# A change to a kernel

A Trainium2 kernel in Tile. Each change is traced through the code before it is run; then its result is given, and at the end why.

## The inputs

From the reference program:

~~~python
D_MODEL = 2048
BATCH = 1
SEQ = 256
DEPTH = 1
D_FF = 5632
GLA_HEADS = 4
GLA_DK = 128
GLA_DV = 256
GLA_CHUNK = 64
GLA_GATE_RANK = 16
GLA_GATE_NORMALIZER = 16.0
MOBA_HEADS = 8
MOBA_HEAD_DIM = 128
MOBA_BLOCK = 256
MOBA_TOPK = 3
MOBA_QUERY_CHUNK = 16
ALIBI_MAX_BIAS = 8.0
NORM_EPS = 1e-6
GLA_QK_WIDTH = GLA_HEADS * GLA_DK
GLA_V_WIDTH = GLA_HEADS * GLA_DV
MOBA_WIDTH = MOBA_HEADS * MOBA_HEAD_DIM
MIX_WIDTH = GLA_V_WIDTH + MOBA_WIDTH
IN_SIZES = (GLA_QK_WIDTH, GLA_QK_WIDTH, GLA_V_WIDTH, GLA_V_WIDTH, GLA_GATE_RANK, MOBA_WIDTH, MOBA_WIDTH, MOBA_WIDTH)
IN_WIDTH = 2 * GLA_QK_WIDTH + 2 * GLA_V_WIDTH + GLA_GATE_RANK + 3 * MOBA_WIDTH
kernel_name = "hybrid_gla_moba_macaron_layer"
_drawn_inputs = setup_inputs
def setup_inputs(seed: int = 0) -> dict:
    key = jax.random.key(seed)
    ks = jax.random.split(key, 18)
    L = DEPTH
    def normal(k, shape, fan_in):
        return jax.random.normal(k, shape, jnp.float32) * (fan_in ** -0.5)
    def gain(k, shape):
        return 1.0 + 0.05 * jax.random.normal(k, shape, jnp.float32)
    return {
        "x": jax.random.normal(ks[0], (BATCH, SEQ, D_MODEL), jnp.float32),
        "ffn1_pre_norm": gain(ks[1], (L, D_MODEL)),
        "ffn1_w_gate": normal(ks[2], (L, D_MODEL, D_FF), D_MODEL),
        "ffn1_w_up": normal(ks[3], (L, D_MODEL, D_FF), D_MODEL),
        "ffn1_w_down": normal(ks[4], (L, D_FF, D_MODEL), D_FF),
        "ffn1_post_norm": gain(ks[5], (L, D_MODEL)),
        "mix_pre_norm": gain(ks[6], (L, D_MODEL)),
        "w_in": normal(ks[7], (L, D_MODEL, IN_WIDTH), D_MODEL),
        "gla_w_decay_up": normal(ks[8], (L, GLA_GATE_RANK, GLA_QK_WIDTH), GLA_GATE_RANK),
        "gla_b_decay": 0.05 * jax.random.normal(ks[9], (L, GLA_QK_WIDTH), jnp.float32),
        "gla_out_norm": gain(ks[10], (L, GLA_DV)),
        "w_out": normal(ks[11], (L, MIX_WIDTH, D_MODEL), MIX_WIDTH),
        "mix_post_norm": gain(ks[12], (L, D_MODEL)),
        "ffn2_pre_norm": gain(ks[13], (L, D_MODEL)),
        "ffn2_w_gate": normal(ks[14], (L, D_MODEL, D_FF), D_MODEL),
        "ffn2_w_up": normal(ks[15], (L, D_MODEL, D_FF), D_MODEL),
        "ffn2_w_down": normal(ks[16], (L, D_FF, D_MODEL), D_FF),
        "ffn2_post_norm": gain(ks[17], (L, D_MODEL)),
    }
def setup_inputs(seed=0):
    import zlib
    import numpy as np
    out = dict(_drawn_inputs(seed))
    spreads = {}
    factors = {'gla_b_decay': 4.357, 'ffn2_post_norm': 3.577}
    for name, (base, spread) in spreads.items():
        noise = np.random.default_rng([zlib.crc32(name.encode()), seed]).standard_normal(out[name].shape)
        drawn = base * np.exp(spread * noise) if base else spread * noise
        out[name] = jnp.asarray(drawn.astype(out[name].dtype))
    for name, factor in factors.items():
        out[name] = (out[name] * factor).astype(out[name].dtype)
    return out
~~~

## The kernel

This version passes the check below. Lines that stand in the diff are not repeated here, as marked.

~~~python
from collections import deque
from contextlib import ExitStack
import numpy as np
import concourse.bass as bass
import concourse.tile as tile
from concourse import mybir
# ... lines 7 to 13 stand in the diff
PSUM = bass.MemoryType.PSUM
P = 128
D = 2048
KT = D // P
# ... lines 18 to 23 stand in the diff
CH = 64
RANK = 16
GATE_NORM = 16.0
# ... lines 27 to 71 stand in the diff
        n = src.shape[-1]
        raw = ring.tile([P, 1024], F32, name="raw", bufs=4)
        w = n // cuts
        for c in range(0, n, w):
            SY.dma_start(raw[:, c:c + w], src[:, c:c + w])
        hi = ring.tile([P, 1024], F32R, name="whi")
        lo = ring.tile([P, 1024], F32R, name="wlo")
        if n == 1024:
            for c in range(0, n, w):
                c = slice(c, c + w)
                A.activation(hi[:, c], raw[:, c], AF.Copy)
                V.tensor_tensor(lo[:, c], raw[:, c], hi[:, c].bitcast(F32), ALU.subtract)
            ready.append((hi, lo))
        else:
            r = raw[:, :n].rearrange("p (h k c) -> p h k c", h=2, c=RANK)
            for half, both in enumerate((hi, lo)):
                nc.gpsimd.memset(both.bitcast(F32), 0.0)
                v = both.rearrange("p (k c) -> p k c", c=P)
                h_, l_ = v[:, :, 0:RANK], v[:, :, RANK:2 * RANK]
# ... lines 91 to 105 stand in the diff
            try:
                return next(side[0])
            except StopIteration:
                side.popleft()
    def idle(n):
        for _ in range(n):
            yield
    def flush():
        while side:
            step()
    def warm(x):
        A.activation(small.tile([P, 1], F32, name="warm"), x, AF.Sqrt)
# ... lines 118 to 356 stand in the diff
            return mp.tile([P, HG, S], F32, name=name, tag="lv", bufs=3)
        def long(name):
            return mp.tile([P, HG, S], F32, name=name, tag="long", bufs=1)
        def flat(x, b):
            return x.rearrange("p h s -> p (h s)").rearrange("p (n b) -> p n b", b=b)
        def block_t(name, scale, act=None, every=None):
# ... lines 363 to 369 stand in the diff
            q = quad(name)
            ts = [tmp.tile([P, 2, S], F32, name="bt") for _ in range(2)]
            for t, p in zip(ts, p2):
                total(t, p, tmp)
            side.append(scaled(q, ts, scale, act))
            return q
# ... lines 376 to 409 stand in the diff
        G = long("G")
# ... lines 411 to 417 stand in the diff
                T.matmul(pz[:, t], gl[:, t * P:(t + 1) * P], wu, start=True, stop=True)
            z, e = tok(lvl("z")), tok(lvl("e"))
            V.tensor_tensor(z, pz, bd[:, None, :].to_broadcast([P, NT, HG * DK]), ALU.add)
            A.activation(e, z, AF.Abs)
            A.activation(e, e, AF.Exp, scale=-1.0)
            A.activation(e, e, AF.Ln, bias=1.0)
            V.scalar_tensor_tensor(z, z, 0.0, e, op0=ALU.min, op1=ALU.subtract)
            yield from idle(IZ)
            pg = pt().rearrange("p a b -> p (a b)").rearrange("p (h s) -> p h s", h=HG)
            for hd in range(HG):
                for t in range(NT):
                    T.matmul(pg[:, hd, t * P:(t + 1) * P], z[:, t, hd * DK:(hd + 1) * DK], cum, start=True, stop=True)
            A.activation(G, pg, AF.Copy)
        side.append(decays())
        gk = block_t("gk", 1.0)
        st = [mp.tile([P, HG, P], F32, name="st%d" % i) for i in range(3)]
        def decayed(s, dd):
            A.activation(dd, dd, AF.Exp)
            for half, src in enumerate((gk, gq)):
                c = slice(half * s, (half + 1) * s)
                V.tensor_tensor(flat(dd, 2 * s)[:, :, c], flat(src, 2 * s)[:, :, c], flat(dd, 2 * s)[:, :, c], ALU.mult)
            return dd
        def own():
            p = pt()
            pv = p.rearrange("p t (h c) -> p t h c", h=HG)
            for t in range(NT):
                c = slice(t * P, (t + 1) * P)
                for hd in range(HG):
                    T.matmul(pv[:, t, hd], gk[:, hd, c], gq[:, hd, c], start=True, stop=True)
            for t in range(NT):
                V.tensor_tensor(st[t], pv[:, t], ident[:, None, :].to_broadcast([P, HG, P]), ALU.mult)
        def level(s):
            dd = lvl("dd")
            gb, db = flat(G, 2 * s), flat(dd, 2 * s)
            ref = gb[:, :, s - 1:s].to_broadcast([P, HG * S // (2 * s), s])
            if s < CH:
                V.tensor_tensor(db[:, :, s:], gb[:, :, s:], ref, ALU.subtract)
            else:
                V.tensor_copy(db[:, :, s:], gb[:, :, s:])
            V.tensor_tensor(db[:, :, :s], ref, gb[:, :, :s], ALU.subtract)
            return decayed(s, dd)
        def level_scores(i, s, m):
            p = pt()
            half = P // 2
            for t in range(NT):
                c = slice(t * P, (t + 1) * P)
                for hd in range(HG):
                    q = m[:, hd, c].rearrange("p (n b) -> p n b", b=2 * s)[:, :, s:]
                    T.matmul(p[:, t, hd * half:(hd + 1) * half], m[:, hd, c], q, start=True, stop=True)
            mk = ms[:, i, :].bitcast(mybir.dt.int32).rearrange("p (n b) -> p n b", b=2 * s)[:, :, s:]
            n = P // (2 * s)
            for t in range(NT):
                V.copy_predicated(st[t].rearrange("p h (n b) -> p h n b", b=2 * s)[:, :, :, s:],
                                  mk[:, None].to_broadcast([P, HG, n, s]),
                                  p[:, t, 0:HG * half].rearrange("p (h n b) -> p h n b", h=HG, b=s))
        def cross():
            dd = lvl("dd")
            c = [slice(i * CH, (i + 1) * CH) for i in range(4)]
            def last(i):
                return G[:, :, (i + 1) * CH - 1:(i + 1) * CH].to_broadcast([P, HG, CH])
            V.tensor_tensor(dd[:, :, c[0]], last(0), G[:, :, c[0]], ALU.subtract)
            V.tensor_tensor(dd[:, :, c[0]], dd[:, :, c[0]], last(1), ALU.add)
            V.tensor_tensor(dd[:, :, c[1]], last(1), G[:, :, c[1]], ALU.subtract)
            V.tensor_copy(dd[:, :, c[2]], G[:, :, c[2]])
            V.tensor_tensor(dd[:, :, c[3]], G[:, :, c[3]], last(2), ALU.add)
            return decayed(P, dd)
        def cross_scores(m):
            p = pt()[:, 0].rearrange("p (h c) -> p h c", h=HG)
            for hd in range(HG):
                T.matmul(p[:, hd], m[:, hd, 0:P], m[:, hd, P:S], start=True, stop=True)
            A.activation(st[2], p, AF.Copy)
        def gla_scores():
            m = level(LEVELS[0])
            yield from idle(2)
            own()
            for i, s in enumerate(LEVELS):
                m2 = level(LEVELS[i + 1]) if i + 1 < len(LEVELS) else cross()
                level_scores(i, s, m)
                m = m2
                yield from idle(2)
            cross_scores(m)
        def gla_out(j):
            p = pt()
            for a in range(2):
                for e_ in range(2):
                    c = slice(a * DV + e_ * P, a * DV + (e_ + 1) * P)
                    o = p[:, a, e_ * S:(e_ + 1) * S]
                    hd = 2 * j + a
                    T.matmul(o[:, 0:P], gv[j][:, 0, c], st[0][:, hd], start=True, stop=True)
                    T.matmul(o[:, P:S], gv[j][:, 0, c], st[2][:, hd], start=True, stop=False)
                    T.matmul(o[:, P:S], gv[j][:, 1, c], st[1][:, hd], start=False, stop=True)
            go.append(lvl("go"))
            o = go[j]
            A.activation(o, p.rearrange("p a (e s) -> p (a e) s", e=2), AF.Copy)
            yield from idle(2)
            sq = []
# ... lines 514 to 522 stand in the diff
            p = pt()
            lg = tmp.tile([P, 2, 384], F32, name="lg")
            lgs.append(lg)
            for a in range(2):
                T.matmul(p[:, a, 0:128], q[:, h0 % 4 + a, 0:P], k[:, h0 % 4 + a, 0:P], start=True, stop=True)
                T.matmul(p[:, a, 128:384], q[:, h0 % 4 + a, P:S], k[:, h0 % 4 + a, 0:S], start=True, stop=True)
                V.scalar_tensor_tensor(lg[:, a], bias, 2.0 ** -(h0 + a + 1), p[:, a, 0:384], op0=ALU.mult, op1=ALU.add)
            yield from idle(2)
            sm = tmp.tile([P, 2, 2, 2], F32, name="sm")
            qs = (slice(0, 128), slice(128, 384))
            for t in range(NT):
                V.tensor_reduce(sm[:, 0, t, :], lg[:, :, qs[t]], AX.X, ALU.max, negate=True)
            for a in range(2):
                for t in range(NT):
                    A.activation(lg[:, a, qs[t]], lg[:, a, qs[t]], AF.Exp, bias=sm[:, 0, t, a:a + 1],
                                 accum_out=sm[:, 1, t, a:a + 1])
            V.reciprocal(sm[:, 1], sm[:, 1])
            for a in range(2):
                for t in range(NT):
                    V.tensor_scalar(lg[:, a, qs[t]], lg[:, a, qs[t]], sm[:, 1, t, a:a + 1], None, op0=ALU.mult)
            yield from idle(2)
        def moba_out(lgs, i, v, o, h0):
            lg = lgs[i]
            p = pt()
            for a in range(2):
                for j in range(3):
                    T.transpose(p[:, a, j * P:(j + 1) * P], lg[:, a, j * P:(j + 1) * P], ident)
            w = tmp.tile([P, 2, 384], F32, name="pw", bufs=1)
            A.activation(w, p[:, :, 0:384], AF.Copy)
            yield from idle(2)
            p = pt()
            for a in range(2):
                c = slice((h0 % 4 + a) * HD, (h0 % 4 + a + 1) * HD)
                T.matmul(p[:, a, 0:S], v[:, 0, c], w[:, a, 0:S], start=True, stop=False)
                T.matmul(p[:, a, P:S], v[:, 1, c], w[:, a, S:384], start=False, stop=True)
# ... lines 558 to 565 stand in the diff
        for half in range(2):
            h0 = 4 * half
            mq = block_t("mq", HD ** -0.5)
            mk = block_t("mk", 1.0)
# ... lines 570 to 576 stand in the diff
        def whole(kt, src):
            A.activation(xh[:, kt, 0:S], src, AF.Copy)
            V.tensor_tensor(xh[:, kt, S:], src, xh[:, kt, 0:S].bitcast(F32), ALU.subtract)
        def moba_rows(hc):
            if hc >= 4:
                for kt in (2 * hc - 8, 2 * hc - 7):
                    whole(kt, mo[kt // 4][:, kt % 4])
        g = block_t("g", 1.0, AF.Silu)
        flush()
        V.tensor_tensor(go[0], go[0], g, ALU.mult)
        g = block_t("g", 1.0, AF.Silu, moba_rows)
        flush()
# ... lines 589 to 623 stand in the diff
    c[:, 0:128] = np.eye(P)
    c[:, 128:256] = 1.0
    same = (i[:, None] // CH) == (i[None, :] // CH)
    c[:, 256:384] = np.where((i[:, None] <= i[None, :]) & same, 1.0 / GATE_NORM, 0.0)
    c[:, 384:512] = np.where(i[None, :] <= i[:, None], i[None, :] - i[:, None], NEG)
    c[:, 512:640] = i[None, :] - i[:, None] - P
    c[:, 640:768] = c[:, 384:512]
    m = np.zeros((P, NL, P), np.float32)
    for n, s in enumerate(LEVELS):
        j, q = i[:, None], i[None, :]
        m[:, n] = (j // (2 * s) == q // (2 * s)) & (j % (2 * s) < s) & (q % (2 * s) >= s)
    m[:, NL - 1] = np.eye(P)
    return c, m
def _lay_out(x, ffn1_pre_norm, ffn1_w_gate, ffn1_w_up, ffn1_w_down, ffn1_post_norm, mix_pre_norm, w_in,
             gla_w_decay_up, gla_b_decay, gla_out_norm, w_out, mix_post_norm, ffn2_pre_norm, ffn2_w_gate,
# ... lines 639 to 676 stand in the diff
~~~

## The check

Each version is built for the chip and then run in the instruction-level simulator with its race detector on. The run must end, and the outputs must be finite and agree with the reference within bounds. A version can fail by a data race, a semaphore race, a deadlock, NaN or inf, wrong values, a read of memory that it has not written, or a refusal by the build. The simulator fills memory that was never written with NaN and refuses most reads of bytes that still belong to an earlier tile. Tile gives a tile its slot at its first write; tiles of one tag take their slots in the order in which the code first writes them, while other ready work may be reordered; a deadlock over slots is found when the kernel is built.

## Change 1, to the kernel above

~~~diff
--- before.py
+++ after.py
@@ -7,7 +7,6 @@
 from concourse._compat import with_exitstack
 F32 = mybir.dt.float32
 F32R = mybir.dt.float32r
-BF16 = mybir.dt.bfloat16
 AF = mybir.ActivationFunctionType
 ALU = mybir.AluOpType
 AX = mybir.AxisListType
@@ -18,6 +17,7 @@
 S = 256
 NT = S // P
 FF = 5632
+NB = FF // 512
 EPS = 1e-6
 HG, DK, DV = 4, 128, 256
 HM, HD = 8, 128
@@ -27,45 +27,43 @@
 LEVELS = (1, 2, 4, 8, 16, 32, 64)
 NL = len(LEVELS) + 1
 NEG = -1.0e30
-GROUPS = (2, 4, 4, 4, 4, 4)
-AHEAD = 5
-HOLD = 0
-LAG = 6
+RING = 7
+LEAD = 4
 IZ = 5
+DOWN_FFN = ((0, 8), (8, 16), (16, 24), (24, 32), (32, 42), (42, 44))
+DOWN_MIX = ((0, 14), (14, 16))
 @with_exitstack
-def layer(ctx, tc, xT, wn, cst, msk, bdec, wup, wglr, gu1, dn1a, dn1b, win, wo_a, wo_b, gu2, dn2a, dn2b, out):
+def layer(ctx, tc, xT, x, wn, wpo, cst, msk, bdec, wup, wglr, gu1, dn1, win, wo, gu2, dn2, out):
     nc = tc.nc
     V, A, T, SY = nc.vector, nc.scalar, nc.tensor, nc.sync
     const = ctx.enter_context(tc.tile_pool(name="const", bufs=1))
-    ring = ctx.enter_context(tc.tile_pool(name="ring", bufs=6))
+    ring = ctx.enter_context(tc.tile_pool(name="ring", bufs=RING))
     big = ctx.enter_context(tc.tile_pool(name="big", bufs=1))
     small = ctx.enter_context(tc.tile_pool(name="small", bufs=2))
     ps = ctx.enter_context(tc.tile_pool(name="ps", bufs=4, space=PSUM))
     order = []
-    def plan_ffn(gu, dna, dnb):
-        ff0 = [sum(GROUPS[:i]) for i in range(len(GROUPS) + 1)]
-        def up(g):
-            order.extend(gu[i] for i in range(ff0[g] * 8, ff0[g + 1] * 8))
-        def down(g):
-            if g == len(GROUPS) - 1:
-                order.extend(dnb[i] for i in range(KT))
-            else:
-                for m in range(4):
-                    order.extend(dna[hc * 4 + m] for hc in range(ff0[g], ff0[g + 1]))
-        up(0)
-        for g in range(1, len(GROUPS)):
-            up(g)
-            down(g - 1)
-        down(len(GROUPS) - 1)
-    plan_ffn(gu1, dn1a, dn1b)
-    order.extend(win[i] for i in range(8))
+    def plan_down(w, groups):
+        n = w.shape[0] // 4
+        for a, b in groups:
+            for m in range(4):
+                order.extend(w[m * n + i] for i in range(a // 2, b // 2))
+    def plan_ffn(gu, dn):
+        def up(*blocks):
+            for b in blocks:
+                order.extend(gu[i] for i in range(b * 16, b * 16 + 16))
+        up(0, 1, 2, 3)
+        for g in range(4):
+            plan_down(dn, DOWN_FFN[g:g + 1])
+            up(*((4, 5), (6, 7), (8, 9), (10,))[g])
+        plan_down(dn, DOWN_FFN[4:])
+    plan_ffn(gu1, dn1)
+    order.extend(win[i] for i in range(24))
     order.append(wglr)
-    order.extend(win[i] for i in range(8, 96))
-    order.extend(wo_a[i] for i in range(8))
-    order.extend(wo_b[i] for i in range(24))
-    plan_ffn(gu2, dn2a, dn2b)
+    order.extend(win[i] for i in range(24, 96))
+    plan_down(wo, DOWN_MIX)
+    plan_ffn(gu2, dn2)
     ready = []
-    used = [0]
+    used, freed = [0], [0]
     def prep(cuts=1):
         i = len(ready)
         src = order[i]
@@ -91,15 +89,18 @@
                 A.activation(h_, r[:, half], AF.Copy)
                 V.tensor_tensor(l_, r[:, half], h_.bitcast(F32), ALU.subtract)
             ready.append((hi, lo))
-    def ahead(n):
-        while len(ready) < min(len(order), used[0] + n):
+    def ahead():
+        while len(ready) < min(len(order), freed[0] + RING):
             prep()
-    def take(n=AHEAD):
+    def take():
         i = used[0]
         used[0] += 1
-        ahead(max(n, 1 - len(ready) + i))
+        ahead()
         got, ready[i] = ready[i], None
         return got
+    def done():
+        freed[0] += 1
+        ahead()
     side = deque()
     def step():
         while side:
@@ -118,239 +119,267 @@
     eps = const.tile([P, 1], F32, name="eps")
     V.memset(eps, EPS)
     warm(eps)
-    wns = const.tile([P, 98], F32, name="wns")
+    wns = const.tile([P, 50], F32, name="wns")
     SY.dma_start(wns, wn)
-    h = big.tile([P, KT, S], F32, name="h")
+    wpre = [wns[:, i * KT:(i + 1) * KT] for i in range(3)]
+    wgla = wns[:, 48:50]
+    h = big.tile([P, NT, D], F32, name="h")
     xh = big.tile([P, KT, 2 * S], F32R, name="xh")
-    for k in range(0, KT, 2):
-        SY.dma_start(h[:, k:k + 2, :], xT[:, k:k + 2, :])
-        if k in (0, 2, 4, 6, 10):
-            prep(2 if k == 0 else 1)
+    f = big.tile([P, 4, NT, 512], F32, name="f")
+    junk = small.tile([P, 512], F32, name="junk", bufs=1)
     cs = const.tile([P, 256], F32, name="cs")
-    SY.dma_start(cs, cst[:, 0:256])
     ident, ones = cs[:, 0:128], cs[:, 128:256]
-    wpost = const.tile([P, 2, KT], F32, name="wpost")
-    V.tensor_scalar_mul(wpost[:, 0], wns[:, 16:32], 0.5)
-    V.tensor_scalar_mul(wpost[:, 1], wns[:, 80:96], 0.5)
     cm = const.tile([P, 512], F32, name="cm")
     ms = const.tile([P, NL, P], F32, name="ms")
     bd = const.tile([P, HG * DK], F32, name="bd")
     wu = const.tile([2 * RANK, HG * DK], F32, name="wu")
     cum, bias = cm[:, 0:128], cm[:, 128:512]
+    wpost = const.tile([P, 4, 512], F32, name="wpost")
     def mixer_constants():
         SY.dma_start(cm, cst[:, 256:768])
         SY.dma_start(ms, msk)
         SY.dma_start(bd, bass.AP(tensor=bdec.tensor, offset=bdec.offset, ap=[[0, P], [1, HG * DK]]))
         SY.dma_start(wu, wup)
+    def post_weight(i, scale):
+        SY.dma_start(wpost, bass.AP(tensor=wpo.tensor, offset=wpo.offset + i * D, ap=[[0, P], [1, D]]))
+        if scale != 1.0:
+            A.activation(wpost, wpost, AF.Copy, scale=scale)
     def pt():
         return ps.tile([P, 2, 512], F32, name="pt")
+    def refined(root, v):
+        w = root.shape[-1]
+        t = lambda name: small.tile([P, w], F32, name=name + str(w), bufs=4)
+        r0, a, rc = t("rs_r"), t("rs_a"), t("rs_c")
+        V.reciprocal(r0, root)
+        V.tensor_tensor(a, r0, r0, ALU.mult)
+        V.tensor_tensor(a, a, v, ALU.mult)
+        V.scalar_tensor_tensor(rc, a, 1.5, r0, op0=ALU.add, op1=ALU.mult)
+        return rc
+    def rstd_tok(parts, n):
+        t = lambda name: small.tile([P, 1], F32, name=name, bufs=4)
+        ss, s, v = t("rt_q"), t("rt_s"), t("rt_v")
+        V.tensor_reduce(ss, parts, AX.X, ALU.add)
+        A.activation(s, ss, AF.Sqrt, bias=eps, scale=1.0 / n)
+        V.tensor_scalar(v, ss, -0.5 / n, -0.5 * EPS, op0=ALU.mult, op1=ALU.add)
+        return refined(s, v)
+    def row_of(cols):
+        p = pt()
+        row = p[:, 0, 0:len(cols) * P]
+        for j, c in enumerate(cols):
+            T.matmul(row[:, j * P:(j + 1) * P], c.to_broadcast([P, P]), ident, start=True, stop=True)
+        return row
     def rstd(groups, n):
         w = len(groups) * NT
         p = pt()
-        col = p[:, :, 0:w // 2]
+        col = p[:, 0, 0:w]
         for j in range(w):
             parts = groups[j // NT]
             c = slice(j % NT * P, (j % NT + 1) * P)
             for i, q in enumerate(parts):
-                T.matmul(p[:, j % 2, j // 2:j // 2 + 1], q[:, c], ones[:, 0:1], start=i == 0, stop=i == len(parts) - 1)
-        def t(name):
-            return small.tile([P, 2, w // 2], F32, name=name + str(w))
-        s, v, r0, a, rc = (t(x) for x in ("rs_s", "rs_v", "rs_r", "rs_a", "rs_c"))
-        root = A.activation(s, col, AF.Sqrt, bias=eps, scale=1.0 / n)
+                T.matmul(p[:, 0, j:j + 1], q[:, c], ones[:, 0:1], start=i == 0, stop=i == len(parts) - 1)
+        s = small.tile([P, w], F32, name="rs_s")
+        v = small.tile([P, w], F32, name="rs_v")
+        A.activation(s, col, AF.Sqrt, bias=eps, scale=1.0 / n)
         V.tensor_scalar(v, col, -0.5 / n, -0.5 * EPS, op0=ALU.mult, op1=ALU.add)
-        V.reciprocal(r0, s)
-        V.tensor_tensor(a, r0, r0, ALU.mult)
-        V.tensor_tensor(a, a, v, ALU.mult)
-        V.scalar_tensor_tensor(rc, a, 1.5, r0, op0=ALU.add, op1=ALU.mult)
-        row = p[:, 0, 0:w * P]
-        for j in range(w):
-            T.matmul(row[:, j * P:(j + 1) * P], rc[:, j % 2, j // 2:j // 2 + 1].to_broadcast([P, P]), ident,
-                     start=True, stop=True)
-        return rc, row, root
-    def split(dst, src, w):
-        a = A.activation(dst[:, 0:S], src, AF.Copy, scale=w)
-        v = V.scalar_tensor_tensor(dst[:, S:2 * S], src, w, dst[:, 0:S].bitcast(F32), op0=ALU.mult, op1=ALU.subtract)
-        return a, v
-    class Squares:
-        def __init__(self):
-            self.acc, self.last = None, None
-        def add(self, x, end=False):
-            if self.acc is None:
-                self.acc = small.tile([P, S], F32, name="acc2", bufs=1)
-                A.activation(self.acc, x, AF.Square)
-                return
-            if self.last is not None:
-                V.tensor_tensor(self.acc, self.acc, self.last, ALU.add)
-            self.last = small.tile([P, S], F32, name="sq")
-            if end:
-                V.tensor_tensor(self.last, x, x, ALU.mult)
-            else:
-                A.activation(self.last, x, AF.Square)
-        def parts(self):
-            return [[self.acc, self.last]]
-    def before_norm(left):
-        return max(AHEAD - HOLD, min(AHEAD, left + AHEAD - HOLD))
+        rc = refined(s, v)
+        return row_of([rc[:, j:j + 1] for j in range(w)])
     def rb(r, n):
         return r[:, None, :].to_broadcast([P, n, S])
-    def mm4(p2, hi, lo, k0, first, last, rhs):
+    def mm4(p2, hi, lo, k0, first, last):
         hv, lv = (x.rearrange("p (k c) -> p k c", k=2) for x in (hi, lo))
         for k in range(2):
-            x = rhs(k0 + k)
+            a = xh[:, k0 + k, :]
             for j in range(4):
                 o = p2[j // 2][:, j % 2]
                 c = slice(j * P, (j + 1) * P)
-                T.matmul(o, hv[:, k, c], x, start=first and k == 0, stop=False)
-                T.matmul(o[:, S:], lv[:, k, c], x[:, 0:S], start=False, stop=last and k == 1)
-    def mm1(o, hi, lo, ks, first, last, rhs):
-        hv, lv = (x.rearrange("p (k c) -> p k c", k=8) for x in (hi, lo))
+                T.matmul(o, hv[:, k, c], a, start=first and k == 0, stop=False)
+                T.matmul(o[:, S:], lv[:, k, c], a[:, 0:S], start=False, stop=last and k == 1)
+    def xrhs(k):
+        return xh[:, k, :]
+    def mmt(o, t, slot, ks, first, last, lhs):
+        hv, lv = (x.rearrange("p (k c) -> p k c", k=2) for x in slot)
         for i, k in enumerate(ks):
-            x = rhs(k)
-            T.matmul(o, hv[:, i], x, start=first and i == 0, stop=False)
-            T.matmul(o[:, S:], lv[:, i], x[:, 0:S], start=False, stop=last and i == 7)
-    def mm1s(o, hi, lo, ks, first, last, rhs):
-        hv, lv = (x.rearrange("p (k c) -> p k c", k=8) for x in (hi, lo))
-        for i, k in enumerate(ks):
-            x = rhs(k)
-            T.matmul(o, hv[:, i], x[:, 0:S], start=first and i == 0, stop=False)
-            T.matmul(o, hv[:, i], x[:, S:], start=False, stop=False)
-            T.matmul(o, lv[:, i], x[:, 0:S], start=False, stop=last and i == 7)
+            a = lhs(k)
+            hi, lo = a[:, t * P:(t + 1) * P], a[:, S + t * P:S + (t + 1) * P]
+            T.matmul(o, hi, hv[:, i], start=first and i == 0, stop=False)
+            T.matmul(o, hi, lv[:, i], start=False, stop=False)
+            T.matmul(o, lo, hv[:, i], start=False, stop=last and i == 1)
     def total(dst, p, tmp):
         b = tmp.tile([P, 2, S], F32, name="tb")
         A.activation(b, p[:, :, S:], AF.Copy)
         V.tensor_tensor(dst, p[:, :, 0:S], b, ALU.add)
-    def xrhs(k):
-        return xh[:, k, :]
-    def ffn(late, wpost_, wpre_next, finish):
+    def columns(p, late=None):
+        n0 = 0
+        if late is not None:
+            lead = []
+            for t in range(NT):
+                late.chunk(t, 0)
+                late.chunk(t, 1)
+                for i in range(LEAD):
+                    if t == 0:
+                        lead.append(take())
+                    mmt(p[:, t], t, lead[i], (2 * i, 2 * i + 1), i == 0, False, xrhs)
+                    if t == 0 and i == 1:
+                        late.update(1)
+                    if t == 1:
+                        done()
+            for t in range(NT):
+                late.chunk(t, 2)
+                late.chunk(t, 3)
+            n0 = LEAD
+        for i in range(n0, 8):
+            slot = take()
+            for t in range(NT):
+                mmt(p[:, t], t, slot, (2 * i, 2 * i + 1), i == 0, i == 7, xrhs)
+            done()
+            step()
+    def down(groups, lhs, fin):
+        ss = [small.tile([P, 4], F32, name="ss%d" % t) for t in range(NT)]
+        for g, (a, b) in enumerate(groups):
+            n = (b - a) // 2
+            if not fin or g < len(groups) - 1:
+                for m in range(4):
+                    p = pt()
+                    for i in range(n):
+                        slot = take()
+                        for t in range(NT):
+                            mmt(p[:, t], t, slot, (a + 2 * i, a + 2 * i + 1), i == 0, i == n - 1, lhs)
+                        done()
+                        step()
+                    if a == 0:
+                        A.activation(f[:, m], p, AF.Copy)
+                    else:
+                        V.tensor_tensor(f[:, m], f[:, m], p, ALU.add)
+                continue
+            warm(eps)
+            slots = []
+            for t in range(NT):
+                for m in range(4):
+                    p = pt()[:, t]
+                    for i in range(n):
+                        if t == 0:
+                            slots.append(take())
+                        mmt(p, t, slots[m * n + i], (a + 2 * i, a + 2 * i + 1), i == 0, i == n - 1, lhs)
+                        if t == 1:
+                            done()
+                    d = f[:, m, t]
+                    V.tensor_tensor(d, d, p, ALU.add)
+                    A.activation(junk, d, AF.Square, accum_out=ss[t][:, m:m + 1])
+                    V.tensor_tensor(d, d, wpost[:, m], ALU.mult)
+                fin(t, ss[t])
+    class Late:
+        def __init__(self, w):
+            self.w = w
+            self.hs = [small.tile([P, 4], F32, name="hs%d" % t) for t in range(NT)]
+            self.rc = [None] * NT
+            self.r = {}
+            self.p = {}
+            self.rr = None
+        def after(self, t, ss):
+            self.r[t] = rstd_tok(ss, D)
+            if t == 0:
+                self.update(0)
+        def update(self, t):
+            for m in range(4):
+                c = h[:, t, m * 512:(m + 1) * 512]
+                V.scalar_tensor_tensor(c, f[:, m, t], self.r[t], c, op0=ALU.mult, op1=ALU.add)
+                A.activation(junk, c, AF.Square, accum_out=self.hs[t][:, m:m + 1])
+            self.rc[t] = rstd_tok(self.hs[t], D)
+        def chunk(self, t, c):
+            if c % 2 == 0:
+                self.p[t] = pt()
+            p = self.p[t][:, c % 2]
+            for j in range(4):
+                k = 4 * c + j
+                T.transpose(p[:, j * P:(j + 1) * P], h[:, t, k * P:(k + 1) * P], ident)
+            for j in range(4):
+                k, w = 4 * c + j, self.w[:, 4 * c + j:4 * c + j + 1]
+                self.split(k, t * P, P, p[:, j * P:(j + 1) * P], w)
+        def split(self, k, c0, n, src, w):
+            hi, lo = xh[:, k, c0:c0 + n], xh[:, k, S + c0:S + c0 + n]
+            A.activation(hi, src, AF.Copy, scale=w)
+            V.scalar_tensor_tensor(lo, src, w, hi.bitcast(F32), op0=ALU.mult, op1=ALU.subtract)
+        def row(self):
+            if self.rr is None:
+                self.rr = small.tile([P, S], F32, name="rr")
+                A.activation(self.rr, row_of(self.rc), AF.Copy)
+            return self.rr
+    def ffn(late, first, post, scale, fin):
         with ExitStack() as es:
             fp = es.enter_context(tc.tile_pool(name="ffn", bufs=1))
-            f = fp.tile([P, KT, S], F32, name="f")
             acts = {}
-            def up(sb):
-                g2, u2 = pt(), pt()
-                for hc in range(8):
-                    hi, lo = take()
-                    mm4((g2, u2), hi, lo, 2 * hc, hc == 0, hc == 7, xrhs)
+            def up(b):
+                g2 = pt()
+                columns(g2, late if b == 0 and not first else None)
+                while None in late.rc:
                     step()
-                t = fp.tile([P, 2, S], F32, name="ft", bufs=2)
-                total(t, g2, fpt)
-                u = fp.tile([P, 2, S], F32, name="fu", bufs=2)
-                total(u, u2, fpt)
-                side.append(swiglu(sb, t, u))
-            def swiglu(sb, t, u):
-                r = late()
-                V.tensor_tensor(t, t, rb(r, 2), ALU.mult)
-                A.activation(t, t, AF.Silu)
-                V.tensor_tensor(u, u, rb(r, 2), ALU.mult)
-                V.tensor_tensor(u, u, t, ALU.mult)
-                a = fp.tile([P, 2, 2 * S], F32R, name="act", bufs=9)
-                A.activation(a[:, :, 0:S], u, AF.Copy)
-                V.tensor_tensor(a[:, :, S:], u, a[:, :, 0:S].bitcast(F32), ALU.subtract)
-                acts[sb] = a
+                s = fp.tile([P, NT, 512], F32, name="fs", bufs=2)
+                for t in range(NT):
+                    A.activation(s[:, t], g2[:, t], AF.Silu, scale=late.rc[t])
+                u2 = pt()
+                columns(u2)
+                for t in range(NT):
+                    V.scalar_tensor_tensor(s[:, t], u2[:, t], late.rc[t], s[:, t], op0=ALU.mult, op1=ALU.mult)
+                side.append(turned(b, s))
+            def turned(b, s):
                 yield
-            fpt = es.enter_context(tc.tile_pool(name="ffnt", bufs=2))
+                p = pt()
+                for j in range(4):
+                    for t in range(NT):
+                        T.transpose(p[:, j // 2, j % 2 * S + t * P:j % 2 * S + (t + 1) * P],
+                                    s[:, t, j * P:(j + 1) * P], ident)
+                src = p.rearrange("p a (j s) -> p (a j) s", s=S)
+                a = fp.tile([P, 4, 2 * S], F32R, name="act", bufs=4)
+                A.activation(a[:, :, 0:S], src, AF.Copy)
+                V.tensor_tensor(a[:, :, S:], src, a[:, :, 0:S].bitcast(F32), ALU.subtract)
+                acts[b] = a
+                yield
             def arhs(k):
-                return acts[k // 2][:, k % 2, :]
-            ff0 = [sum(GROUPS[:i]) for i in range(len(GROUPS) + 1)]
-            sums = Squares()
-            def down(g):
-                k0, nk = 2 * ff0[g], 2 * GROUPS[g]
-                if g == len(GROUPS) - 1:
-                    for m in range(KT):
-                        hi, lo = take(before_norm(KT - 1 - m))
-                        p = pt()[:, 0, 0:S]
-                        mm1s(p, hi, lo, range(k0, k0 + nk), True, True, arhs)
-                        V.tensor_tensor(f[:, m], f[:, m], p, ALU.add)
-                        sums.add(f[:, m], m == KT - 1)
-                        if m == 1:
-                            warm(sums.acc[:, 0:1])
-                        A.activation(f[:, m], f[:, m], AF.Copy, scale=wpost_[:, m:m + 1])
-                    return
-                for m in range(4):
-                    p2 = (pt(), pt())
-                    for i in range(nk // 2):
-                        hi, lo = take()
-                        mm4(p2, hi, lo, k0 + 2 * i, i == 0, i == nk // 2 - 1, arhs)
-                        step()
-                    for j in range(2):
-                        d = f[:, 4 * m + 2 * j:4 * m + 2 * j + 2, :]
-                        b = fpt.tile([P, 2, S], F32, name="tb")
-                        A.activation(b, p2[j][:, :, S:], AF.Copy)
-                        if g == 0:
-                            V.tensor_tensor(d, p2[j][:, :, 0:S], b, ALU.add)
-                        else:
-                            V.tensor_tensor(d, d, p2[j][:, :, 0:S], ALU.add)
-                            V.tensor_tensor(d, d, b, ALU.add)
-            def ups(g):
-                for sb in range(ff0[g], ff0[g + 1]):
-                    up(sb)
-            ups(0)
-            for g in range(1, len(GROUPS)):
-                ups(g)
-                down(g - 1)
-                if g == 1 and wpre_next is not None:
-                    mixer_constants()
-            down(len(GROUPS) - 1)
-            finish(lambda k, n: f[:, k:k + n], sums.parts(), wpre_next, fpt)
-    def add_norm(x, parts, wpre_next, tmp):
-        with tc.high_priority(offset=400):
-            _, row, root = rstd(parts, D)
-            rr = tmp.tile([P, S], F32, name="rrow", tag="pw", bufs=1)
-            for k, n in [(0, 1), (1, 1)] + [(k, 2) for k in range(2, KT, 2)]:
-                t = tmp.tile([P, 2, S], F32, name="an", tag="tb")[:, 0:n]
-                V.tensor_tensor(t, x(k, n), rb(row if k < 2 else rr, n), ALU.mult)
-                if k == 0:
-                    A.activation(rr, row, AF.Copy)
-                V.tensor_tensor(h[:, k:k + n], h[:, k:k + n], t, ALU.add)
-                for j in range(k, k + n):
-                    done = split(xh[:, j, :], h[:, j], wpre_next[:, j:j + 1])
-                    if j == 1:
-                        first = done
-        with tc.issue_after(first[0].ins), tc.issue_after(first[1].ins):
-            ahead(AHEAD)
-    def write_out(x, parts, _, tmp):
-        with tc.high_priority(offset=400):
-            _, row, _ = rstd(parts, D)
-            for k in range(0, KT, 2):
-                o, hk = x(k, 2), h[:, k:k + 2]
-                V.tensor_tensor(o, o, rb(row, 2), ALU.mult)
-                if k in (2, 6, 10):
-                    nc.gpsimd.tensor_tensor(o, o, hk, ALU.add)
-                    A.dma_start(out[:, k:k + 2, :], o)
-                else:
-                    V.tensor_tensor(o, o, hk, ALU.add)
-                    SY.dma_start(out[:, k:k + 2, :], o)
-    class Late:
-        def __init__(self):
-            self.got = None
-            self.work = self.steps()
-            side.append(self.work)
-        def steps(self):
-            acc = small.tile([P, 2, S], F32, name="acc", bufs=1)
-            for k in range(0, KT, 2):
-                sq = acc if k == 0 else small.tile([P, 2, S], F32, name="sq2")
-                A.activation(sq, h[:, k:k + 2, :], AF.Square)
-                if k:
-                    V.tensor_tensor(acc, acc, sq, ALU.add)
-                if k % 4:
-                    yield
-            yield from idle(LAG)
-            rc, row, _ = rstd([[acc[:, 0], acc[:, 1]]], D)
-            rr = small.tile([P, S], F32, name="rr")
-            A.activation(rr, row, AF.Copy)
-            self.got = rc, rr
-        def both(self):
-            while self.got is None:
-                step()
-            return self.got
-        def __call__(self):
-            return self.both()[1]
-    for k in range(KT):
-        split(xh[:, k, :], h[:, k], wns[:, k:k + 1])
-    ffn(Late(), wpost[:, 0], wns[:, 32:48], add_norm)
+                return acts[k // 4][:, k % 4, :]
+            def ups(*blocks):
+                for b in blocks:
+                    up(b)
+            ups(0, 1, 2, 3)
+            for g in range(4):
+                if g == 1:
+                    post_weight(post, scale)
+                    if first:
+                        mixer_constants()
+                down(DOWN_FFN[g:g + 1], arhs, None)
+                ups(*((4, 5), (6, 7), (8, 9), (10,))[g])
+            down(DOWN_FFN[4:], arhs, fin)
+    def write_out(t, ss):
+        r = rstd_tok(ss, D)
+        for m in range(4):
+            c = h[:, t, m * 512:(m + 1) * 512]
+            V.scalar_tensor_tensor(c, f[:, m, t], r, c, op0=ALU.mult, op1=ALU.add)
+            (SY if m % 2 == 0 else A).dma_start(out[t * P:(t + 1) * P, m * 512:(m + 1) * 512], c)
+    late = Late(wpre[0])
+    with tc.tile_pool(name="first", bufs=1) as first:
+        hT = first.tile([P, KT, S], F32, name="hT")
+        for k in range(0, KT, 2):
+            SY.dma_start(hT[:, k:k + 2, :], xT[:, k:k + 2, :])
+            if k in (0, 2, 4, 6, 10):
+                prep(2 if k == 0 else 1)
+        SY.dma_start(cs, cst[:, 0:256])
+        for k in range(KT):
+            late.split(k, 0, S, hT[:, k], late.w[:, k:k + 1])
+    def first_norm():
+        for t in range(NT):
+            SY.dma_start(h[:, t], x[t * P:(t + 1) * P, :])
+            yield
+        for t in range(NT):
+            for m in range(4):
+                A.activation(junk, h[:, t, m * 512:(m + 1) * 512], AF.Square, accum_out=late.hs[t][:, m:m + 1])
+            late.rc[t] = rstd_tok(late.hs[t], D)
+            yield
+    side.append(first_norm())
+    mixer_in = Late(wpre[1])
+    ffn(late, True, 0, 0.5, mixer_in.after)
     with ExitStack() as es:
         mp = es.enter_context(tc.tile_pool(name="mix", bufs=1))
         tmp = es.enter_context(tc.tile_pool(name="mixt", bufs=2))
-        late = Late()
+        late = mixer_in
         def quad(name):
             return mp.tile([P, 4, S], F32, name=name, tag="quad", bufs=4)
         def lvl(name):
@@ -363,7 +392,8 @@
             p2 = (pt(), pt())
             for hc in range(8):
                 hi, lo = take()
-                mm4(p2, hi, lo, 2 * hc, hc == 0, hc == 7, xrhs)
+                mm4(p2, hi, lo, 2 * hc, hc == 0, hc == 7)
+                done()
                 step()
                 if every is not None:
                     every(hc)
@@ -376,34 +406,24 @@
         def scaled(q, ts, scale, act):
             for j, t in enumerate(ts):
                 d = q[:, 2 * j:2 * j + 2, :]
-                V.scalar_tensor_tensor(d, t, scale, rb(late(), 2), op0=ALU.mult, op1=ALU.mult)
+                V.scalar_tensor_tensor(d, t, scale, rb(late.row(), 2), op0=ALU.mult, op1=ALU.mult)
                 if act is not None:
                     A.activation(d, d, act)
             yield
-        def block_v():
+        def block_v(n, late_=None):
             p = pt()
-            for hc in range(8):
-                hi, lo = take()
-                hv, lv = (x.rearrange("p (k c) -> p k c", k=2) for x in (hi, lo))
-                for k in range(2):
-                    kt = 2 * hc + k
-                    for t in range(NT):
-                        a = xh[:, kt, t * P:(t + 1) * P]
-                        b = xh[:, kt, S + t * P:S + (t + 1) * P]
-                        T.matmul(p[:, t], a, hv[:, k], start=kt == 0, stop=False)
-                        T.matmul(p[:, t], a, lv[:, k], start=False, stop=False)
-                        T.matmul(p[:, t], b, hv[:, k], start=False, stop=kt == KT - 1)
-                step()
-            v = mp.tile([P, NT, 512], F32, name="v", tag="v", bufs=4)
-            rc = late.both()[0]
-            for t in range(NT):
-                A.activation(v[:, t], p[:, t], AF.Copy, scale=rc[:, t])
+            columns(p, late_)
+            v = f[:, n]
+            for t in range(NT):
+                A.activation(v[:, t], p[:, t], AF.Copy, scale=late.rc[t])
             return v
+        gv = [block_v(0, late), block_v(1)]
         gq = block_t("gq", DK ** -0.5)
         p = pt()[:, 0]
         for half, both in enumerate(take()):
             for i in range(8):
                 T.matmul(p, both[:, i * P:(i + 1) * P], xh[:, 8 * half + i, :], start=half + i == 0, stop=half + i == 8)
+        done()
         gl = mp.tile([2 * RANK, S], F32, name="gl")
         A.activation(gl, p[:2 * RANK, S:], AF.Copy)
         V.tensor_tensor(gl, p[:2 * RANK, 0:S], gl, ALU.add)
@@ -411,7 +431,7 @@
         def tok(x):
             return x.rearrange("p h s -> p (h s)").rearrange("p (t c) -> p t c", t=NT)
         def decays():
-            V.tensor_tensor(gl, gl, late()[:2 * RANK], ALU.mult)
+            V.tensor_tensor(gl, gl, late.row()[:2 * RANK], ALU.mult)
             yield
             pz = pt()
             for t in range(NT):
@@ -514,9 +534,9 @@
             for a in range(2):
                 sq.append(tmp.tile([P, 2, S], F32, name="sqo", tag="bt"))
                 A.activation(sq[a], o[:, 2 * a:2 * a + 2], AF.Square)
-            _, row, _ = rstd([[x[:, 0], x[:, 1]] for x in sq], DV)
+            row = rstd([[x[:, 0], x[:, 1]] for x in sq], DV)
             for i in range(4):
-                V.scalar_tensor_tensor(o[:, i], o[:, i], wns[:, 96 + i % 2:97 + i % 2],
+                V.scalar_tensor_tensor(o[:, i], o[:, i], wgla[:, i % 2:i % 2 + 1],
                                        row[:, i // 2 * S:(i // 2 + 1) * S], op0=ALU.mult, op1=ALU.mult)
             yield
         def moba_scores(q, k, h0, lgs):
@@ -558,8 +578,6 @@
             A.activation(o[:, h0 % 4:h0 % 4 + 2, :], p[:, :, 0:S], AF.Copy)
             yield from idle(2)
         side.append(gla_scores())
-        gv = [block_v()]
-        gv.append(block_v())
         go, mo = [], []
         for j in range(2):
             side.append(gla_out(j))
@@ -570,7 +588,7 @@
             lgs = []
             for i in range(2):
                 side.append(moba_scores(mq, mk, h0 + 2 * i, lgs))
-            mv = block_v()
+            mv = block_v(2 + half)
             mo.append(lvl("mo") if half == 0 else long("mo"))
             for i in range(2):
                 side.append(moba_out(lgs, i, mv, mo[half], h0 + 2 * i))
@@ -589,35 +607,13 @@
         V.tensor_tensor(go[1], go[1], g, ALU.mult)
         for i in range(8):
             whole(8 + i, go[i // 4][:, i % 4])
-        mo_ = [mp.tile([P, 4, S], F32, name="m%d" % i, tag="v", bufs=4) for i in range(4)]
-        sums = Squares()
-        p2 = (pt(), pt())
-        for hc in range(8):
-            hi, lo = take()
-            mm4(p2, hi, lo, 2 * hc, hc == 0, hc == 7, xrhs)
-        for j in range(2):
-            total(mo_[0][:, 2 * j:2 * j + 2], p2[j], tmp)
-        for j in range(KT):
-            d = mo_[j // 4][:, j % 4]
-            if j >= 4:
-                p = pt()[:, 0, 0:S]
-                for half in range(2):
-                    hi, lo = take(before_norm(2 * (KT - 1 - j) + 1 - half))
-                    mm1s(p, hi, lo, range(8 * half, 8 * half + 8), half == 0, half == 1, xrhs)
-            else:
-                p = d
-            sums.add(p)
-            if j == 5:
-                warm(sums.acc[:, 0:1])
-            A.activation(d, p, AF.Copy, scale=wns[:, 48 + j:49 + j])
-        add_norm(lambda k, n: mo_[k // 4][:, k % 4:k % 4 + n], sums.parts(), wns[:, 64:80], tmp)
-    ffn(Late(), wpost[:, 1], None, write_out)
+        post_weight(1, 1.0)
+        ffn2_in = Late(wpre[2])
+        down(DOWN_MIX, xrhs, ffn2_in.after)
+    ffn(ffn2_in, False, 2, 0.5, write_out)
 def _halves(w, cols):
     k, n = w.shape
     return w.reshape(k // 256, 2, P, n // cols, cols).transpose(3, 0, 2, 1, 4)
-def _tiles(w):
-    k, n = w.shape
-    return w.reshape(k // 1024, 8, P, n // P, P).transpose(3, 0, 2, 1, 4).reshape(-1, P, 1024)
 def _constants():
     i = np.arange(P)
     c = np.zeros((P, 768), np.float32)
@@ -639,38 +635,33 @@
              ffn2_w_up, ffn2_w_down, ffn2_post_norm):
     a = {}
     a["xT"] = x[0].T.reshape(KT, P, S).transpose(1, 0, 2)
+    a["x"] = x[0]
     col = lambda w: w.reshape(-1, P).T
-    a["wn"] = np.concatenate([col(w[0]) for w in (ffn1_pre_norm, ffn1_post_norm, mix_pre_norm, mix_post_norm,
-                                                  ffn2_pre_norm, ffn2_post_norm, gla_out_norm)], axis=1)
+    a["wn"] = np.concatenate([col(w[0]) for w in (ffn1_pre_norm, mix_pre_norm, ffn2_pre_norm, gla_out_norm)], axis=1)
+    a["wpo"] = np.concatenate([ffn1_post_norm, mix_post_norm, ffn2_post_norm])
     a["cst"], a["msk"] = _constants()
     a["bdec"] = gla_b_decay[0]
     a["wup"] = np.concatenate([gla_w_decay_up[0], gla_w_decay_up[0]])
-    k1 = 256 * sum(GROUPS[:-1])
     for n, (g, u, d) in (("1", (ffn1_w_gate, ffn1_w_up, ffn1_w_down)), ("2", (ffn2_w_gate, ffn2_w_up, ffn2_w_down))):
-        a["gu" + n] = np.concatenate([_halves(g[0], 256), _halves(u[0], 256)], axis=-1).reshape(-1, P, 1024)
-        a["dn" + n + "a"] = _halves(d[0][:k1], 512).transpose(1, 0, 2, 3, 4).reshape(-1, P, 1024)
-        a["dn" + n + "b"] = _tiles(d[0][k1:])
+        a["gu" + n] = np.stack([_halves(g[0], 512), _halves(u[0], 512)], axis=1).reshape(-1, P, 1024)
+        a["dn" + n] = _halves(d[0], 512).reshape(-1, P, 1024)
     w = w_in[0]
     o = np.cumsum([0, HG * DK, HG * DK, HG * DV, HG * DV, RANK, HM * HD, HM * HD, HM * HD])
     a["wglr"] = w[:, o[4]:o[5]].reshape(KT, P, RANK).transpose(1, 0, 2).reshape(P, KT * RANK)
-    starts = [o[0], o[1], o[2], o[2] + 512, o[5], o[6], o[7], o[5] + 512, o[6] + 512, o[7] + 512, o[3], o[3] + 512]
+    starts = [o[2], o[2] + 512, o[0], o[1], o[5], o[6], o[7], o[5] + 512, o[6] + 512, o[7] + 512, o[3], o[3] + 512]
     a["win"] = np.concatenate([_halves(w[:, s:s + 512], 512).reshape(-1, P, 1024) for s in starts])
-    wo = np.concatenate([w_out[0][1024:], w_out[0][:1024]])
-    a["wo_a"] = _halves(wo[:, :512], 512).reshape(-1, P, 1024)
-    a["wo_b"] = _tiles(wo[:, 512:])
+    a["wo"] = _halves(np.concatenate([w_out[0][1024:], w_out[0][:1024]]), 512).reshape(-1, P, 1024)
     return {k: np.ascontiguousarray(v) for k, v in a.items()}
-_ORDER = ["xT", "wn", "cst", "msk", "bdec", "wup", "wglr", "gu1", "dn1a", "dn1b", "win", "wo_a", "wo_b", "gu2",
-          "dn2a", "dn2b"]
+_ORDER = ["xT", "x", "wn", "wpo", "cst", "msk", "bdec", "wup", "wglr", "gu1", "dn1", "win", "wo", "gu2", "dn2"]
 def kernel(**inputs):
     import concourse.bacc as bacc
     from concourse.bass_utils import run_bass_kernel_spmd
     arrays = _lay_out(**{k: np.asarray(v) for k, v in inputs.items()})
-    nc = bacc.Bacc("TRN2", target_bir_lowering=False, num_devices=1)
+    nc = bacc.Bacc("TRN2", target_bir_lowering=False, num_devices=1, dynamic_dma_scratch_size=1024)
     args = [nc.dram_tensor("in_" + n, arrays[n].shape, mybir.dt.from_np(arrays[n].dtype), kind="ExternalInput").ap()
             for n in _ORDER]
-    args.append(nc.dram_tensor("out_0", (P, KT, S), F32, kind="ExternalOutput").ap())
+    args.append(nc.dram_tensor("out_0", (S, D), F32, kind="ExternalOutput").ap())
     with tile.TileContext(nc) as tc:
         layer(tc, *args)
     r = run_bass_kernel_spmd(nc, [{"in_" + n: arrays[n] for n in _ORDER}], core_ids=[0])
-    got = r.results[0]["out_0"]
-    return np.ascontiguousarray(got.transpose(1, 0, 2).reshape(D, S).T)[None]
+    return np.ascontiguousarray(r.results[0]["out_0"])[None]
~~~

### Trace

1. Hunks in order, no verdict.
- BF16 goes. `RING = 7`, `LEAD = 4` and the down group lists arrive.
- Weight order is rebuilt by `plan_down` and `plan_ffn`; `freed` and `done()` bound prefetch.
- `h` becomes token-major [P,2,2048], and `f` [P,4,2,512] and `junk` are resident. `wpost` becomes [P,4,512], filled by broadcast DMA.
- `refined`, `rstd_tok`, `row_of`, `mmt` and `columns` are new, and `down` and `Late` are rewritten. FFN outputs are token-major and transposed back in `turned`.
- Mixer: both `gv` blocks move ahead of `gq`; v lives in `f`; the output projection uses `down(DOWN_MIX, ...)`.
- Host layouts, `dynamic_dma_scratch_size=1024` and the output shape change.

2. Does the order consumed equal the order planned? `gu` stacks to (11,2,8,...) = 176 tiles. Block b gives 8 gate then 8 up, as `columns(g2)` and `columns(u2)` take them. `dn` is 4 x 22 = 88, and `w[m * n + i]` with i in a/2..b/2 matches the m, i loops. The final group (42,44) takes one slot per m at t=0. `win` takes v, v, q, then `wglr`, then k, mq, mk, mv, mq, mk, mv, g, g; `starts` agrees. `wo` has 32 tiles, cut 0..6 and 7, with MoBA rows first, matching `whole(kt)` for 0..7. All agree.

3. Can the ring starve? `ahead` prepares up to `freed+7`. The most slots held undone is 4, in late `columns` and in the final group. The new pair n reuses pair n-7, whose readers are already issued. At the first take freed=0, used=1, ready=7. Closed.

4. Matmul geometry. `mmt` uses lhsT `a[:, t*P:...]` [128,128] and rhs `hv[:, i]` [128,512], so the output `p[:, t]` is one bank. Terms are hi·hi, hi·lo and lo·hi. start falls on the first of i==0 and stop on the last lo term. The two t groups are in separate banks, so the zero-region rule in the Trainium skill's "PSUM" page (a `first_mm` clears its whole bank) does not hurt. `row_of` and `rstd` open several groups in one bank, but each is finished before the next starts.

5. Do `acts` exist when read, with `bufs=4`? Blocks 0..3 fill four slots and group (0,8) ends blocks 0 and 1 before block 4 is turned. At (16,24), block 5 is still queued; step 1 yields and step 2 (after i=1) fills `acts[5]`; i=2 reads k=20, block 5. At (32,42), block 10 fills after i=1 and is read at i=4. It takes block 6's slot, dead after (24,32). `fs` with two buffers: block b is turned during block b+1 or during the down group that follows it. Closed.

6. Residual order. `after(0)` runs `update(0)`; `after(1)` only sets `r[1]`. Late `columns` runs chunks (0,0),(0,1), then `update(1)` at i==1, before chunk (1,0). The lead covers k 0..7, exactly chunks 0 and 1; chunks 2 and 3 precede i=4. `update(1)` reads `f[:, m, 1]` before `block_v(0)` overwrites `f[:, 0]`. For the first FFN `first_norm` loads h and sets both rc in four steps, before the `Silu`. All four `f` slices used as v are consumed before the mix `down` rewrites them, because `flush()` lies between.

7. Tag `rs_c1`, four buffers. Writes: ffn1 rc0, rc1; mixer r0, rc0, r1, rc1; ffn2 r0, rc0, r1, rc1; output r, r. The fifth, mixer r1, takes the slot of ffn1 rc0, whose last reader is up(10), earlier. The eighth, ffn2 rc0, finds a slot free: even mixer rc0 was last read earlier, at `block_v(3)`. The output values find slots free, those of ffn2 r0 and r1, both finished. Closed.

8. The `bt` tag (bufs=2) after moving the v blocks: sixteen side steps vanished. After gk, the queue is scaled(gk), gla_scores (2+14 yields), two gla_out. The mq block makes steps 1-8 and mk 9-16, so gla_scores is unfinished and scaled(mq) is still queued when mk's `total` writes two new `bt` tiles. In code order the reads freeing mq's tiles come later. Is that a cycle? scaled(mq) needs mq's `bt` tiles, `rr`, and the third of four `quad` slots: all available, with no PSUM tile, no `tb`, and nothing from mk. So it is ready work that may run ahead, releasing the slots. The `sqo` tiles then await scaled(mk), which needs mk's tiles, `rr` and the fourth quad slot. mk's two PSUM tiles meanwhile leave scaled(mq) unblocked. In the second half mk2 also precedes scaled(mq2); that needs a free quad slot, and gq and gk have theirs last read in `cross`, by readers that were issued and do not depend on mk2. No cycle appears, though this depends on reordering.

9. PSUM tag: 4 x 2 banks = 8. Late `columns` has g2 plus two chunk tiles; `block_t` has two plus at most a tile and a row from side work. All fit.

10. Space in the mixer, bytes per partition. const: 32+224+1024+2048+4096+2048+2048+8192 = 19712. ring: 16384+57344 = 73728. big: 16384+32768+16384 = 65536. small about 5696. mix: 16384+12288+4096+1024+6144 = 39936. mixt: 4096+4096+6144+64+3072 = 17472. Sum 222080. The limit is 229376-1024 = 228352, leaving 6272. The FFN pool is 8192+32768 = 40960, less than the mixer's. The small scratch would matter only to DMAs issued from GpSimd, and the printed lines have none.

11. Operands. `V.tensor_tensor(f[:, m], f[:, m], p, ...)`, `split` and the up product each have one PSUM input. `turned` reads `src` from PSUM and `a` from SBUF. PSUM writes come from PE only. The broadcast load into `wpost` [P,4,512] uses a 2-D source pattern [P,2048]; element counts and order agree, yet whether the builder demands equal rank is not settled by the printed lines or by the Trainium skill.

12. Values. `wpo` rows are post gains; the square is taken before the multiply by `wpost[:, m]`, with scale 0.5, 1.0, 0.5. `wgla` is columns 48..49. `refined` gives (1.5 - 0.5·v·r²)·r. `turned` puts block j at k = 4b+j with tokens at t*P. The output is (256,2048), returned with a batch axis.

13. Weighing: no certain fault was found. The riskiest spots are the early reuse of `bt`, closed by `V.scalar_tensor_tensor(d, t, scale, rb(late.row(), 2), ...)` needing nothing from mk, and the rank of the `wpost` load. A slot deadlock is the leading alternative, a build refusal the next. The forecast is a pass.

Verdict before the run: it passes the check (chance of passing: 77 in 100).

### Result

The version passed the check. It also gave the right result on a Trainium2 chip.

## Why change 1 passed

A near version was refused by the build:

~~~text
ValueError: Not enough space for pool "mixt" with 17.0625 kb per partition, max_allocated=0 in MemoryType.SB. There was 8.03125 kb per partition left
  Pool allocated at kernel.py:381
  line 665, in kernel: layer(tc, *args)
~~~

From that version to this one:

~~~diff
--- before.py
+++ after.py
@@ -658,5 +658,5 @@
     from concourse.bass_utils import run_bass_kernel_spmd
     arrays = _lay_out(**{k: np.asarray(v) for k, v in inputs.items()})
-    nc = bacc.Bacc("TRN2", target_bir_lowering=False, num_devices=1)
+    nc = bacc.Bacc("TRN2", target_bir_lowering=False, num_devices=1, dynamic_dma_scratch_size=1024)
     args = [nc.dram_tensor("in_" + n, arrays[n].shape, mybir.dt.from_np(arrays[n].dtype), kind="ExternalInput").ap()
             for n in _ORDER]
~~~

The tightest place is SBUF in the mixer, where `const`, `ring`, `big`, `small`, `mix` and `mixt` are all live. The change adds a seventh ring pair (`RING = 7`), a resident `f` of 16384 bytes per partition and an 8192-byte `wpost`.

The near version differs in one argument and was refused: pool "mixt" needs 17.0625 kb and 8.03125 kb was left. The need recounts exactly: 4096 + 4096 + 6144 + 64 + 3072 = 17472 bytes.

A skill page puts the DMA-descriptor scratch at 16 KiB of the 224 KiB active. `dynamic_dma_scratch_size=1024` reduces it to 1 KiB, likely returning 15 KiB: 8.03125 + 15 = 23.03125 KiB, so the pool fits with 5.96875 KiB over. The rule that decides is the builder's space check, shown by the message; the 16 KiB figure is the skill page's.

The scratch serves SWDGE descriptors issued from GpSimd. The printed kernel issues its DMAs from `SY` and `A`, and uses GpSimd only for `nc.gpsimd.memset`. The version also gave the right result on the chip.

The trace in hindsight. The forecast was right. Step 10 decided it by charging only 1024 bytes of scratch.

Step 10, "leaving 6272": the message implies 8224 + 15360 - 17472 = 6112. Its listed tiles recount correctly, so 160 bytes remain unidentified.

Step 5, "At (16,24), block 5 is still queued": false. `ups` 6 and 7 precede that group, so block 7 is queued, and `acts[5]` was filled during (8,16). The conclusion stands.

The result settles step 11's doubt about the `wpost` load's rank, and step 8's dependence on reordering over `bt`: the build found no slot cycle.

To carry over. When a change adds resident buffers or ring slots, add up every pool live at the fullest point together with the DMA scratch. Where the scratch is cut, check that no DMA is issued from GpSimd, or that its descriptors still fit.
